# A change to a kernel

A Trainium2 kernel in raw Bass. Each change is traced through the code before it is run; then its result is given, and at the end why.

## The inputs

From the reference program:

~~~python
D_MODEL = 1024
BATCH = 1
SEQ = 1024
DEPTH = 2
DEC_BATCH = 1
DEC_SEQ = 32
PAST_LEN = 512
CHUNK = 64
QBLK = 128
PLE_DIM = 256
ROPE_THETA = 500000.0
EPS = 1e-6
NEG_INF = -1e30
A_HEADS = 8
A_DH = 64
A_WIDTH = A_HEADS * 2 * A_DH
A_ROT = A_DH // 4
B_HEADS = 16
B_DH = 64
B_WIDTH = B_HEADS * B_DH
N_A = (DEPTH + 1) // 2
N_B = DEPTH // 2
kernel_name = 'hybrid_diffattn_stickbreak_stream_step'
_drawn_inputs = setup_inputs
def setup_inputs(seed: int = 0) -> dict:
    key = jax.random.key(seed)
    ks = jax.random.split(key, 24)
    f32 = jnp.float32
    def nrm(k, shape, scale=1.0):
        return jax.random.normal(k, shape, f32) * scale
    return {
        'x_prompt': nrm(ks[0], (BATCH, SEQ, D_MODEL)),
        'x_sample': nrm(ks[1], (DEC_BATCH, DEC_SEQ, D_MODEL)),
        'cache_a_k': nrm(ks[2], (N_A, DEC_BATCH, PAST_LEN, A_HEADS, 2, A_DH)),
        'cache_a_v': nrm(ks[3], (N_A, DEC_BATCH, PAST_LEN, A_HEADS, 2 * A_DH)),
        'cache_b_k': nrm(ks[4], (N_B, DEC_BATCH, PAST_LEN, B_HEADS, B_DH)),
        'cache_b_v': nrm(ks[5], (N_B, DEC_BATCH, PAST_LEN, B_HEADS, B_DH)),
        'p_prompt': nrm(ks[6], (DEPTH, BATCH, SEQ, PLE_DIM)),
        'p_sample': nrm(ks[7], (DEPTH, DEC_BATCH, DEC_SEQ, PLE_DIM)),
        'a_norm_g': 1.0 + nrm(ks[8], (N_A, D_MODEL), 0.02),
        'a_w_in': nrm(ks[9], (N_A, D_MODEL, 4 * A_WIDTH), D_MODEL ** -0.5),
        'a_lam_q1': nrm(ks[10], (N_A, A_DH), 0.1),
        'a_lam_k1': nrm(ks[11], (N_A, A_DH), 0.1),
        'a_lam_q2': nrm(ks[12], (N_A, A_DH), 0.1),
        'a_lam_k2': nrm(ks[13], (N_A, A_DH), 0.1),
        'a_subln_g': 1.0 + nrm(ks[14], (N_A, 2 * A_DH), 0.02),
        'a_w_out': nrm(ks[15], (N_A, A_WIDTH, D_MODEL), A_WIDTH ** -0.5),
        'b_norm_g': 1.0 + nrm(ks[16], (N_B, D_MODEL), 0.02),
        'b_w_in': nrm(ks[17], (N_B, D_MODEL, 4 * B_WIDTH), D_MODEL ** -0.5),
        'b_w_out': nrm(ks[18], (N_B, B_WIDTH, D_MODEL), B_WIDTH ** -0.5),
        'ple_w_proj': nrm(ks[19], (DEPTH, PLE_DIM, D_MODEL), PLE_DIM ** -0.5),
        'ple_w_gate': nrm(ks[20], (DEPTH, D_MODEL, D_MODEL), D_MODEL ** -0.5),
        'final_norm_g': 1.0 + nrm(ks[21], (D_MODEL,), 0.02),
    }
def setup_inputs(seed=0):
    import zlib
    import numpy as np
    out = dict(_drawn_inputs(seed))
    spreads = {}
    factors = {'a_norm_g': 2.985,
     'a_lam_q1': 8.0,
     'a_subln_g': 7.198,
     'b_norm_g': 8.066,
     'final_norm_g': 7.545,
     'cache_a_v': 2.882,
     'cache_b_k': 2.742,
     'a_lam_q2': 3.006}
    for name, (base, spread) in spreads.items():
        noise = np.random.default_rng([zlib.crc32(name.encode()), seed]).standard_normal(out[name].shape)
        drawn = base * np.exp(spread * noise) if base else spread * noise
        out[name] = __import__('jax').numpy.asarray(drawn.astype(out[name].dtype))
    for name, factor in factors.items():
        out[name] = (out[name] * factor).astype(out[name].dtype)
    return out
~~~

## The kernel

This version passes the check below. Parts that the changes do not touch are left out, as marked.

~~~python
import math
from contextlib import ExitStack
import numpy as np
import concourse.bass as bass
from concourse import mybir
F32 = mybir.dt.float32
F32R = mybir.dt.float32r
ACT = mybir.ActivationFunctionType
ALU = mybir.AluOpType
AX = mybir.AxisListType
P = 128
D = 1024
KT = D // P
SEQ, DEC, PAST = 1024, 32, 512
# ... lines 15 to 18 left out
DH = 64
# ... lines 20 to 25 left out
QC = 512
# ... lines 27 to 29 left out
CHUNKS = [(0, QC), (QC, QC), (SEQ, DEC)]
GC = ROWS // 3
GATES = [(c * GC, GC) for c in range(3)]
GATED = (2, 3, 3)
TILES = [(t, P) for t in range(NT)] + [(NT, DEC)]
OUT_SLOTS = STAGES * QC // D
CREDIT = 1
class Count:
    def __init__(self, per, r):
        self.per, self.r, self.seen = per, r, {}
    def nth(self, x, k):
        return self.r * self.per[x] + k + CREDIT
    def before(self, x):
        return self.nth(x, 0)
    def all(self, x):
        return self.nth(x, self.per[x])
    def next(self, x):
        self.seen[x] = self.seen.get(x, 0) + 1
        return self.nth(x, self.seen[x])
def semaphores(nc, ctx, name, per):
    made = {x: nc.alloc_semaphore(f"{name}_{x}") for x in per}
    sems = list(made.values())
# ... lines 52 to 56 left out
def start_credits(eng, S):
    for sem in S.values():
# ... lines 59 to 62 left out
        last = pe.matmul(out, x, y, start=start and n == 0, stop=stop and n == 2, **kw)
# ... lines 64 to 66 left out
def norm_phase(nc, top, name, x_in, gain, ident, h, w_in, stage):
    with ExitStack() as ctx:
        sb = lambda n, s, dt=F32: ctx.enter_context(nc.sbuf_tensor(f"{name}_{n}", s, dt))
# ... lines 70 to 79 left out
        S = semaphores(nc, ctx, name, per)
# ... lines 81 to 84 left out
        def rounds(eng, front, back=None):
            def pair(i, last):
                for u in range(2):
                    front(Count(per, i + u), 2 * i + u + 1, 1 - u, DEC if last and u else P)
                    if back:
                        back(Count(per, i), 2 * i + u, u, P)
# ... lines 91 to 108 left out
        def _(act):
            act.preload_act_table_set("natural_log_exp_and_others")
            act.wait_ge(S["fill"], 1 + 1)
            def statistics(at, t, u, n):
                act.wait_ge(S[loaded[u]], at.nth(loaded[u], 16))
                act.activation(sq[0:n, :], xt[0:n, u, :], ACT.Square,
                               accum_out=ss[0:n, u:u + 1]).then_inc(S["sum"], 1)
                act.wait_ge(S["sum"], at.nth("sum", u + 1))
                act.activation(ss[0:n, u:u + 1], ss[0:n, u:u + 1], ACT.Ln, scale=1.0 / D,
                               bias=eps[0:n, 0:1]).then_inc(S["log"], 1)
                act.wait_ge(S["log"], at.nth("log", u + 1))
                act.activation(rstd[0:n, u:u + 1], ss[0:n, u:u + 1], ACT.Exp,
                               scale=-0.5).then_inc(S["rstd"], 1)
            def high(at, t, u, n):
                act.wait_ge(S["turned"], at.nth("turned", u + 1))
                act.activation(h[0][:, :, bass.ds(t * P, n)], ps[:, u, :, 0:n], ACT.Copy).then_inc(S["high"], 1)
            rounds(act, statistics, high)
        @block.vector
        def _(dve):
# ... lines 128 to 130 left out
            def scale(at, t, u, n):
                dve.wait_ge(S["rstd"], at.nth("rstd", u + 1))
                if after_first(t):
                    dve.wait_ge(S["low"], at.nth("low", u - 1))
                dve.scalar_tensor_tensor(out=hn[0:n, u, :], in0=xt[0:n, u, :], scalar=rstd[0:n, u:u + 1],
                                         in1=gb[0:n, :], op0=ALU.mult, op1=ALU.mult).then_inc(S["h"], 1)
            def low(at, t, u, n):
                dve.wait_ge(S["high"], at.nth("high", u + 1))
                cols = bass.ds(t * P, n)
                dve.tensor_tensor(h[1][:, :, cols], ps[:, u, :, 0:n], h[0][:, :, cols].bitcast(F32),
                                  ALU.subtract).then_inc(S["low"], 1)
# ... lines 142 to 144 left out
        def _(pe):
            def turn(at, t, u, n):
                pe.wait_ge(S["h"], at.nth("h", u + 1))
                if after_first(t):
                    pe.wait_ge(S["low"], at.nth("low", u - 1))
# ... lines 150 to 153 left out
def attention_layer(nc, top, name, h, w_in, k_past, v_past, k_out, v_out, o_dram, w_out, consts, stage, core):
    ident = consts["ident"]
    with ExitStack() as ctx:
        sb = lambda n, s, dt=F32: ctx.enter_context(nc.sbuf_tensor(f"{name}_{n}", s, dt))
        pb = lambda n, s: ctx.enter_context(nc.psum_tensor(f"{name}_{n}", s, F32))
# ... lines 159 to 167 left out
        pj = pb("pj", [P, 3, 512])
        acc = pb("acc", [P, 512])
        sc = pb("sc", [P, 4, 512])
# ... lines 171 to 176 left out
        table.update(out_high=0, out_low=0, **{f"out_loaded{k}": 0 for k in range(KT)})
        table.update(core.TABLE)
        S = semaphores(nc, ctx, name, table)
        rows_ready = core.ROWS
        B = dict(tok=tok, qk=qk, kpt=kpt, vp=vp, gate=gate, gtmp=gtmp, o=o, pj=pj, acc=acc, sc=sc,
                 ident=ident, **core.memory(sb))
# ... lines 183 to 190 left out
        def out_raw(k):
            slot = k % OUT_SLOTS
# ... lines 193 to 196 left out
        def split_w_low(dve, g, k):
            dve.wait_ge(S["w_high"], Count(table, g).nth("w_high", k + 1))
            dve.tensor_tensor(w[1][:, k, :], stage[:, k % STAGES, :], w[0][:, k, :].bitcast(F32),
                              ALU.subtract).then_inc(S["w_low"], 1)
        @block.sync
        def _(sp):
# ... lines 203 to 206 left out
            def body(r, more):
                at = Count(table, r)
                sp.wait_ge(S["pv"], at.before("pv"))
                sp.wait_ge(S["turned_high"], at.before("turned_high"))
# ... lines 211 to 228 left out
                for c in core.STORED:
                    c0, cn = CHUNKS[c]
                    sp.wait_ge(S["o_ready"], at.next("o_ready"))
                    sp.dma_start(o_dram[bass.ds(r, 1), :, c0:c0 + cn].rearrange("o p n -> p (o n)"),
                                 o[:, c0:c0 + cn]).then_inc(S[f"o_stored{c}"], 16)
# ... lines 234 to 250 left out
        def _(act):
# ... lines 252 to 255 left out
            def body(r, more):
                at = Count(table, r)
                act.wait_ge(S["tok_stored"], at.before("tok_stored"))
                act.wait_ge(S["pv"], at.before("pv"))
# ... lines 260 to 267 left out
                def gate_raw(c):
                    c0, cn = GATES[c]
                    act.wait_ge(S["g_ready"], at.next("g_ready"))
                    act.wait_ge(S["o_ready"], at.before("o_ready"))
                    act.activation(gate[:, c0:c0 + cn], pj[:, core.GATE_BANK[c], 0:cn], ACT.Copy).then_inc(S["g_raw"], 1)
                def gate_log(c):
                    g = gtmp[:, c % 2, 0:GC]
                    act.wait_ge(S["g_clamped"], at.next("g_clamped"))
                    act.activation(g, g, ACT.Exp, scale=-1.0).then_inc(S["g_exp"], 1)
                    act.wait_ge(S["g_exp"], at.next("g_exp"))
                    act.activation(g, g, ACT.Ln, bias=1.0).then_inc(S["g_log"], 1)
                def gate_sigmoid(c):
                    g = gtmp[:, c % 2, 0:GC]
                    act.wait_ge(S["g_soft"], at.next("g_soft"))
                    act.activation(g, g, ACT.Exp, scale=-1.0).then_inc(S["g_sig"], 1)
                for t, n in TILES:
                    act.wait_ge(S["pj_tok"], at.next("pj_tok"))
                    act.activation(tok[0:n, t, 0:P], pj[0:n, t % 2, 0:P], ACT.Copy, scale=DH ** -0.5)
                    act.activation(tok[0:n, t, P:], pj[0:n, t % 2, P:3 * P], ACT.Copy).then_inc(S["tok_ready"], 1)
# ... lines 287 to 305 left out
        def _(dve):
# ... lines 307 to 317 left out
            def body(r, more):
                at = Count(table, r)
                def turned_low(n):
# ... lines 321 to 327 left out
                    dve.tensor_tensor(out, src, sub.bitcast(F32), ALU.subtract).then_inc(S["turned_low"], 1)
                def gate_clamp(c):
                    c0, cn = GATES[c]
# ... lines 331 to 335 left out
                def gate_soft(c):
                    c0, cn = GATES[c]
# ... lines 338 to 343 left out
                def next_weights(k):
                    if more:
                        split_w_low(dve, r + 1, k)
                    else:
                        dve.wait_ge(S["out_high"], k + 1 + 1)
                        dve.tensor_tensor(out_weights(h, 1, k), out_raw(k), out_weights(h, 0, k).bitcast(F32),
                                          ALU.subtract).then_inc(S["out_low"], 1)
# ... lines 351 to 353 left out
        def _(pool):
            pool.wait_ge(S["fill"], 1 + 1)
            def body(r, more):
                at = Count(table, r)
                def gate_product(c):
                    c0, cn = GATES[c]
                    g = gate[:, c0:c0 + cn]
                    pool.wait_ge(S["g_sig"], at.next("g_sig"))
                    pool.tensor_tensor(g, g, gtmp[:, c % 2, 0:cn], ALU.mult).then_inc(S["g_done"], 1)
# ... lines 363 to 365 left out
        def _(pe):
            pe.wait_ge(S["fill"], 1 + 1)
            def body(r, more):
                at = Count(table, r)
                pe.wait_ge(S["w_low"], at.all("w_low"))
                pe.wait_ge(S[core.PJ_LEFT], at.before(core.PJ_LEFT))
# ... lines 372 to 378 left out
                def turn(n):
                    if n == 0:
                        pe.wait_ge(S["o_ready"], at.before("o_ready"))
                    if n >= TURN_BANKS:
                        pe.wait_ge(S["turned_low"], at.nth("turned_low", n - TURN_BANKS + 1))
                    bank = turned_bank(n)
# ... lines 385 to 401 left out
                def gate_project(c):
                    c0, cn = GATES[c]
                    if c == 0:
                        pe.wait_ge(S[core.G_LEFT], at.before(core.G_LEFT))
# ... lines 406 to 418 left out
class DifferentialAttention:
    UNITS = [(qb * P, P, (qb + 1) * P) for qb in range(NT)] + [(SEQ, DEC, PAST + DEC)]
# ... lines 421 to 424 left out
    TABLE = dict(rope=9, pool_link=9, scores=18, neg_max=18, probs=18, weights=9, w_turned=14, moved=14,
# ... lines 426 to 428 left out
    def memory(self, sb):
        return dict(p=([sb(f"p{u}0", [P, SEQ]) for u in range(3)], [sb(f"p{u}1", [P, SEQ]) for u in range(2)]),
                    wt=sb("wt", [P, NT, QC]), wt_sample=sb("wt_sample", [P, PB + 1, DEC]), mean=sb("mean", [P, P]), eps=sb("eps", [P, 1]),
                    mx=sb("mx", [P, 2, 2]), nm=sb("nm", [P, 2, 2]), sums=sb("sums", [P, 2, 2]),
# ... lines 433 to 443 left out
    def scores_of(self, u, c, B):
        q0, n, nk = self.UNITS[u]
        first = self.bank_of(u) * 512
        return B["sc"][0:n, 2 * c:2 * c + 2, :].rearrange("p a n -> p (a n)")[:, first:first + nk]
# ... lines 448 to 451 left out
    def sums_bank(c, B):
        return B["sc"][:, 0, :] if c == 2 else B["acc"][:, :]
    @staticmethod
    def var_bank(c, B):
        return B["sc"][:, 1, :] if c == 2 else B["pj"][:, 2, :]
    def gpsimd(self, pool, at, S, B, gate_product):
        tok, ra = B["tok"], B["ra"]
        for t, n in TILES:
            pool.wait_ge(S["tok_ready"], at.next("tok_ready"))
            pool.wait_ge(S["rope"], at.nth("rope", t))
            x = tok[0:n, t, 0:2 * P].rearrange("p (c d) -> p c d", d=DH)
            xc, xs = ra[0:n, 0], ra[0:n, 1]
            pool.tensor_tensor(xc, x[:, :, 0:16], self.cos[0:n, t], ALU.mult)
            pool.tensor_tensor(xs, x[:, :, 0:16], self.sin[0:n, t], ALU.mult).then_inc(S["pool_link"], 1)
            pool.wait_ge(S["pool_link"], at.next("pool_link"))
            pool.tensor_tensor(x[:, :, 0:8], xc[:, :, 0:8], xs[:, :, 8:16], ALU.subtract)
            pool.tensor_tensor(x[:, :, 8:16], xc[:, :, 8:16], xs[:, :, 0:8], ALU.add).then_inc(S["rope"], 1)
        for c in range(3):
            gate_product(c)
    def tensor(self, pe, at, S, B, gate_project):
        sc, pj, acc, wt, p = B["sc"], B["pj"], B["acc"], B["wt"], B["p"]
        ring = [0]
        def score(u, c):
            q0, n, nk = self.UNITS[u]
# ... lines 476 to 479 left out
            else:
                pe.wait_ge(S["probs"], at.before("probs"))
# ... lines 482 to 484 left out
            f = slice(c * DH, (c + 1) * DH)
# ... lines 486 to 488 left out
            for rhs, k, kn in keys:
                last = three(pe, sc[0:n, 2 * c + self.bank_of(u) + k // 512, k % 512:k % 512 + kn],
                             [x[f, 0, q0:q0 + n] for x in B["qk"]], rhs, True, True)
            last.then_inc(S["scores"], 1)
        def turn_weights(u):
            q0, n, nk = self.UNITS[u]
            pe.wait_ge(S["weights"], at.nth("weights", u + 1))
            for k0, nb, rows in self.groups_of(u):
# ... lines 497 to 500 left out
                bank = pj[0:rows, ring[0] % 2, 0:nb * n].rearrange("p (b n) -> p b n", n=n)
                for b in range(nb):
                    k = (k0 + b) * P
                    last = pe.transpose(bank[:, b, :], p[0][u % 3][0:n, k:k + rows], B["ident"][0:n, 0:n])
                last.then_inc(S["w_turned"], 1)
                ring[0] += 1
        def values(c):
            c0, cn = CHUNKS[c]
            if c == 0:
                pe.wait_ge(S["turned_low"], at.all("turned_low"))
                pe.wait_ge(S["o_ready"], at.before("o_ready"))
            elif c == 1:
                pe.wait_ge(S["o_ready"], at.nth("o_ready", 1))
            else:
                pe.wait_ge(S["probs"], at.all("probs"))
            pe.wait_ge(S["moved"], at.nth("moved", sum(len(self.groups_of(u)) for u in range({0: 4, 1: 8, 2: 9}[c]))))
            out = self.sums_bank(c, B)
            if c == 2:
                for b in range(PB):
                    pe.matmul(out[:, 0:cn], B["vp"][:, b, :], B["wt_sample"][:, b, :], start=b == 0, stop=False)
                last = pe.matmul(out[:, 0:cn], B["tok"][0:DEC, NT, 2 * P:], B["wt_sample"][0:DEC, PB, :],
                                 start=False, stop=True)
            else:
                blocks = 4 * (c + 1)
                for b in range(blocks):
                    q = max(0, b * P - c0)
                    last = pe.matmul(out[:, q:], B["tok"][:, b, 2 * P:], wt[:, b, q:],
                                     start=b == 0, stop=b == blocks - 1)
            last.then_inc(S["pv"], 1)
        def variance(c):
            cn = CHUNKS[c][1]
# ... lines 532 to 536 left out
            pe.matmul(self.var_bank(c, B)[:, 0:cn], B["mean"][:, :], B["gtmp"][:, c % 2, 0:cn], start=True,
                      stop=True).then_inc(S["var"], 1)
        for u in range(NT + 1):
            for c in range(2):
                score(u, c)
            if u - 3 in self.CHUNK_END:
                values(self.CHUNK_END[u - 3])
# ... lines 544 to 550 left out
        values(1)
        turn_weights(NT)
        values(2)
        variance(1)
        variance(2)
    def scalar(self, act, at, S, B, next_weights, gate):
        p, sc, wt = B["p"], B["sc"], B["wt"]
        gate_raw, gate_log, gate_sigmoid = gate
        ring = [0]
        def probs(u, c):
            q0, n, nk = self.UNITS[u]
            if u >= 3:
                act.wait_ge(S["w_turned"], at.nth("w_turned", sum(len(self.groups_of(x)) for x in range(u - 2))))
            act.wait_ge(S["neg_max"], at.next("neg_max"))
            act.activation(p[c][u % (3 - c)][0:n, 0:nk], self.scores_of(u, c, B),
                                  ACT.Exp, bias=B["nm"][0:n, u % 2, c:c + 1],
                                  accum_out=B["sums"][0:n, u % 2, c:c + 1]).then_inc(S["probs"], 1)
        def move(u):
            q0, n, nk = self.UNITS[u]
            if u == 4:
                act.wait_ge(S["pv"], at.nth("pv", 1))
            off = q0 % QC
            for k0, nb, rows in self.groups_of(u):
                act.wait_ge(S["w_turned"], at.next("w_turned"))
                bank = B["pj"][0:rows, ring[0] % 2, 0:nb * n].rearrange("p (b n) -> p b n", n=n)
                out = B["wt_sample"][0:rows, k0:k0 + nb, :] if u == NT else wt[0:rows, k0:k0 + nb, off:off + n]
                act.activation(out, bank, ACT.Copy).then_inc(S["moved"], 1)
                ring[0] += 1
        def square(c):
            cn = CHUNKS[c][1]
            act.wait_ge(S["pv"], at.next("pv"))
            act.wait_ge(S["g_done"], at.all("g_done"))
            act.activation(B["gtmp"][:, c % 2, 0:cn], self.sums_bank(c, B)[:, 0:cn], ACT.Square).then_inc(S["squared"], 1)
        def norm(c):
            c0, cn = CHUNKS[c]
            act.wait_ge(S["var"], at.next("var"))
            act.wait_ge(S[f"o_stored{c}"], at.before(f"o_stored{c}"))
            r = B["o"][:, c0:c0 + cn]
            act.activation(r, self.var_bank(c, B)[:, 0:cn], ACT.Ln, bias=B["eps"][:, 0:1]).then_inc(S["log"], 1)
            act.wait_ge(S["log"], at.next("log"))
            act.activation(r, r, ACT.Exp, scale=-0.5).then_inc(S["rstd"], 1)
# ... lines 592 to 620 left out
    def vector(self, dve, at, S, B, next_weights, gate):
        sc, p, mx, nm, sums = B["sc"], B["p"], B["mx"], B["nm"], B["sums"]
        def maxima(u, c):
            q0, n, nk = self.UNITS[u]
# ... lines 625 to 631 left out
            dve.tensor_scalar(nm[0:n, u % 2, c:c + 1], mx[0:n, u % 2, c:c + 1], -1.0, None, ALU.mult).then_inc(S["neg_max"], 1)
        def combine(u):
            q0, n, nk = self.UNITS[u]
            dve.wait_ge(S["probs"], at.next("probs"))
            dve.wait_ge(S["probs"], at.next("probs"))
            s, a, b = sums[0:n, u % 2], p[0][u % 3][0:n, 0:nk], p[1][u % 2][0:n, 0:nk]
            dve.reciprocal(s, s).then_inc(S["dve_link"], 1)
            dve.wait_ge(S["dve_link"], at.next("dve_link"))
            dve.tensor_scalar(s[:, 1:2], s[:, 1:2], self.neg_lam[0:n, 0:1], None, ALU.mult).then_inc(S["dve_link"], 1)
            dve.wait_ge(S["dve_link"], at.next("dve_link"))
            dve.tensor_scalar(b, b, s[:, 1:2], None, ALU.mult).then_inc(S["dve_link"], 1)
            dve.wait_ge(S["dve_link"], at.next("dve_link"))
            dve.scalar_tensor_tensor(out=a, in0=a, scalar=s[:, 0:1], in1=b, op0=ALU.mult, op1=ALU.add).then_inc(S["weights"], 1)
        def finish(c):
            c0, cn = CHUNKS[c]
            out = B["o"][:, c0:c0 + cn]
            dve.wait_ge(S["rstd"], at.next("rstd"))
            dve.wait_ge(S["g_done"], at.nth("g_done", GATED[c]))
            dve.tensor_tensor(out, self.sums_bank(c, B)[:, 0:cn], out, ALU.mult).then_inc(S["dve_link"], 1)
            dve.wait_ge(S["dve_link"], at.next("dve_link"))
            dve.scalar_tensor_tensor(out=out, in0=out, scalar=self.gain[:, 0:1],
                                            in1=B["gate"][:, c0:c0 + cn], op0=ALU.mult, op1=ALU.mult).then_inc(S["o_ready"], 1)
# ... lines 654 to 671 left out
        combine(NT)
        next_weights(KT - 2)
        next_weights(KT - 1)
        finish(1)
        finish(2)
class StickBreaking:
    UNITS = ([(0, b, hd) for b in range(4) for hd in range(2)] + [(2, 0, 0)]
             + [(1, b, hd) for b in range(8) for hd in range(2)])
    N = len(UNITS)
    PAIRS = [(0, b) for b in range(4)] + [(2, 0)] + [(1, b) for b in range(8)]
    NP = len(PAIRS)
    BANKS = 3
    WEIGHTS_AT = range(3, 11)
    SB = PB + 1
    SN = SB * DEC
    ROWS, PJ_LEFT, G_LEFT = "tok_ready", "pv", "keep"
# ... lines 688 to 705 stand in the diff
    def units(self, i):
        c, b = self.PAIRS[i]
        return [s for s, x in enumerate(self.UNITS) if x[0:2] == (c, b)]
    def pair(self, s):
        return self.PAIRS.index(self.UNITS[s][0:2])
    def through(self, i):
        return self.units(i)[-1] + 1
    def carried(self, i):
        return sum(c < 2 and b > 0 for c, b in self.PAIRS[0:i + 1])
    def added(self, i):
        return sum(c < 2 for c, b in self.PAIRS[0:i + 1])
    def span(self, c, b):
        q = max(0, b * P - c * QC)
        return q, QC - q, b >= 4 * c
    def views(self, s, B):
        c, b, hd = self.UNITS[s]
# ... lines 722 to 733 stand in the diff
        def scores(i):
            c, b = self.PAIRS[i]
            q = 0 if c == 2 else self.span(c, b)[0]
            if i >= self.BANKS:
                pe.wait_ge(S["a"], at.nth("a", self.through(i - self.BANKS)))
            else:
                pe.wait_ge(S["a"], at.before("a"))
            if i == 0:
                pe.wait_ge(S["turned_low"], at.nth("turned_low", NT + 1))
            if i == 2:
                pe.wait_ge(S["g_raw"], at.all("g_raw"))
            if c == 2:
                pe.wait_ge(S["turned_low"], at.all("turned_low"))
                s = self.units(i)[0]
                for b in range(self.SB):
                    for hd in range(2):
                        f = slice(hd * DH, (hd + 1) * DH)
                        keys = [x[f, b * P:(b + 1) * P] for x in B["kpt"]] if b < PB else [x[f, 1, SEQ:] for x in qk]
                        last = three(pe, self.views(s, B)[0][:, hd, b * DEC:(b + 1) * DEC], keys,
                                     [x[f, 0, SEQ:ROWS] for x in qk], b == 0, True, skip_group_check=True)
                last.then_inc(S["z"], 1)
                return
            high, low = qk
            for n, (x, y) in enumerate(((high, high), (low, high), (high, low))):
                for s in self.units(i):
                    hd = self.UNITS[s][2]
                    f = slice(hd * DH, (hd + 1) * DH)
                    last = pe.matmul(self.bank(s, B)[:, q:], x[f, 1, b * P:(b + 1) * P],
                                     y[f, 0, c * QC + q:(c + 1) * QC], start=n == 0, stop=n == 2,
                                     skip_group_check=True)
                    if n == 2:
                        last.then_inc(S["z"], 1)
        def after(s):
# ... lines 767 to 774 stand in the diff
                    last = pe.matmul(slot[:, hd, :], tri[:, :], sp[:, hd, :], **add)
# ... lines 776 to 782 stand in the diff
            n = self.carried(i)
            if n == 1:
                pe.wait_ge(S["g_raw"], at.nth("g_raw", 1))
# ... lines 786 to 795 stand in the diff
            pe.wait_ge(S["a"], at.nth("a", self.through(i)))
            if i == 0:
                pe.wait_ge(S["turned_low"], at.all("turned_low"))
                pe.wait_ge(S["o_ready"], at.before("o_ready"))
            elif self.PAIRS[i - 1][0] == 2:
                pe.wait_ge(S["o_ready"], at.nth("o_ready", 2))
            else:
                pe.wait_ge(S["added"], at.nth("added", self.added(i - 1)))
            if c == 2:
                a = B["a"][self.units(i)[0] % 4]
                for b in range(self.SB):
                    for hd in range(2):
                        f = slice(hd * DH, (hd + 1) * DH)
                        v = B["vp"][:, b, f] if b < PB else B["tok"][:, NT, 2 * P + hd * DH:2 * P + (hd + 1) * DH]
                        col = hd * self.SN + b * DEC
                        last = pe.matmul(acc[f, 0:DEC], v, a[:, col:col + DEC], start=b == 0,
                                         stop=b == PB, skip_group_check=True)
            else:
                q = self.span(c, b)[0]
                for s in self.units(i):
                    hd = self.UNITS[s][2]
                    last = pe.matmul(acc[hd * DH:(hd + 1) * DH, q:], B["tok"][:, b, 2 * P + hd * DH:2 * P + (hd + 1) * DH],
                                     B["a"][s % 4][:, q:], start=True, stop=True, skip_group_check=True)
            last.then_inc(S["pv"], 1)
        gate_project(1)
        gate_project(2)
# ... lines 822 to 834 stand in the diff
            m = self.views(s, B)[1]
            act.wait_ge(S["clamped"], at.next("clamped"))
            act.activation(m, m, ACT.Exp).then_inc(S["exp"], 1)
        def log(s):
            m = self.views(s, B)[1]
            act.wait_ge(S["exp"], at.next("exp"))
            act.activation(m, m, ACT.Ln, bias=1.0).then_inc(S["log"], 1)
        def weights(s):
            slot, _, _, a = self.views(s, B)
            act.wait_ge(S["after"], at.next("after"))
            if s >= 4:
                act.wait_ge(S["pv"], at.nth("pv", self.pair(s - 4) + 1))
            act.activation(a, slot, ACT.Exp).then_inc(S["a"], 1)
        def keep(i):
            n = self.carried(i)
            q = self.span(*self.PAIRS[i])[0]
            act.wait_ge(S["sums"], at.next("sums"))
            if n > 2:
                act.wait_ge(S["scaled"], at.nth("scaled", n - 2))
            else:
                act.wait_ge(S["scaled"], at.before("scaled"))
            act.activation(B["keep"][n % 2][:, q:], B["pj"][:, 2, q:], ACT.Exp).then_inc(S["keep"], 1)
# ... lines 857 to 862 left out
        for i in range(self.NP + 1):
            if i < self.NP:
                for s in self.units(i):
                    exp(s)
                for s in self.units(i):
                    log(s)
# ... lines 869 to 872 left out
            if i >= 1:
                for s in self.units(i - 1):
                    weights(s)
                if self.PAIRS[i - 1][1] > 0:
                    keep(i - 1)
            if i in self.WEIGHTS_AT:
                next_weights(self.WEIGHTS_AT.index(i))
    def vector(self, dve, at, S, B, next_weights, gate):
        strict, strict_sample = self.masks["strict"], self.masks["strict_sample"]
        gate_clamp, gate_soft = gate
        o, acc = B["o"], B["acc"]
        def clamp(s):
            slot, m, _, _ = self.views(s, B)
            dve.wait_ge(S["z"], at.next("z"))
            if s >= 3:
                dve.wait_ge(S["soft"], at.nth("soft", s - 2))
            else:
                dve.wait_ge(S["soft"], at.before("soft"))
            dve.tensor_scalar(m, slot, SOFT_MAX, None, ALU.min).then_inc(S["clamped"], 1)
        def softplus(s):
# ... lines 893 to 904 stand in the diff
            elif c < 2:
                ins.then_inc(S["dve_link"], 1)
                dve.wait_ge(S["dve_link"], at.next("dve_link"))
                dve.tensor_tensor(sp[:, 0:P], sp[:, 0:P], strict[:, :], ALU.mult).then_inc(S["soft"], 1)
            else:
                ins.then_inc(S["dve_link"], 1)
                dve.wait_ge(S["dve_link"], at.next("dve_link"))
                new = sp[:, :, PB * DEC:]
                dve.tensor_tensor(new, new, strict_sample[:, :, :], ALU.mult).then_inc(S["dve_link"], 1)
                dve.wait_ge(S["dve_link"], at.next("dve_link"))
                rs = B["rs"]
                dve.tensor_copy(rs[:, :, PB - 1, :], new).then_inc(S["dve_link"], 1)
                dve.wait_ge(S["dve_link"], at.next("dve_link"))
                for b in reversed(range(PB - 1)):
                    ins = dve.tensor_tensor(rs[:, :, b, :], rs[:, :, b + 1, :], sp[:, :, (b + 1) * DEC:(b + 2) * DEC],
                                            ALU.add)
                    if b:
                        ins.then_inc(S["dve_link"], 1)
# ... lines 923 to 928 stand in the diff
            dve.wait_ge(S["pv"], at.next("pv"))
            gated = B["gate"][:, c0:c0 + cn]
            if c == 2:
                dve.wait_ge(S["g_done"], at.nth("g_done", GATED[c]))
                dve.wait_ge(S[f"o_stored{c}"], at.before(f"o_stored{c}"))
                dve.tensor_tensor(o[:, c0:], acc[:, 0:cn], gated, ALU.mult).then_inc(S["o_ready"], 1)
                return
            q = self.span(c, b)[0]
            if b == 0:
                dve.wait_ge(S[f"o_stored{c}"], at.before(f"o_stored{c}"))
                dve.tensor_copy(o[:, c0:c0 + cn], acc[:, :]).then_inc(S["added"], 1)
                return
            dve.wait_ge(S["scaled"], at.next("scaled"))
            out = o[:, c0 + q:c0 + cn]
            dve.tensor_tensor(out, acc[:, q:], out, ALU.add).then_inc(S["added"], 1)
            if b == 4 * c + 3:
                dve.wait_ge(S["added"], at.nth("added", self.added(i)))
                dve.wait_ge(S["g_done"], at.nth("g_done", GATED[c]))
                out = o[:, c0:c0 + cn]
                dve.tensor_tensor(out, out, gated, ALU.mult).then_inc(S["o_ready"], 1)
        gate_clamp(0)
        gate_soft(0)
        gate_clamp(1)
        gate_soft(1)
        gate_clamp(2)
        for i in range(self.NP + 2):
            if i < self.NP:
                for s in self.units(i):
# ... lines 957 to 962 stand in the diff
                add(i - 2)
# ... lines 964 to 980 stand in the diff
        sb = lambda n, s, dt=F32: ctx.enter_context(nc.sbuf_tensor(f"{name}_{n}", s, dt))
        pb = lambda n, s: ctx.enter_context(nc.psum_tensor(f"{name}_{n}", s, F32))
        NW = PT + KT
        TILE_0_AT = 3
        w = [sb("w_high", [P, NW, D], F32R), sb("w_low", [P, NW, D], F32R)]
        stage = sb("stage", [P, 2, D])
        xt, x1, xo, sig = sb("xt", [P, D]), sb("x1", [P, D]), sb("xo", [P, D]), sb("sig", [P, D])
        pt = sb("pt", [P, PLE])
        if final_gain is not None:
            gb, yo = sb("gb", [P, D]), sb("yo", [P, D])
            ss, rstd, eps = sb("ss", [P, 1]), sb("rstd", [P, 1]), sb("eps", [P, 1])
        ot = sb("ot", [P, KT, P])
        os_ = [sb("o_high", [P, KT, P], F32R), sb("o_low", [P, KT, P], F32R)]
        xs = [sb("x_high", [P, KT, P], F32R), sb("x_low", [P, KT, P], F32R)]
        ps_ = [sb("p_high", [P, PT, P], F32R), sb("p_low", [P, PT, P], F32R)]
        y, xtr, gt, pp = (pb(n, [P, 2, 512]) for n in ("y", "xtr", "gt", "pp"))
        flat = lambda b, n: b[0:n, :, :].rearrange("p a n -> p (a n)")
        per = dict(
            w_even=16, w_odd=16, w_high=NW, w_low=NW, o_loaded=16, x_loaded=16, p_loaded=16, o_high=1,
            o_low=1, y=1, x1=1, p_turned=1, turned=1, p_high=1, p_low=1, x_high=1, x_low=1, mixed=1, clamped=1, exp=1,
            log=1, soft=1, sig=1, copied=1,
            x_out=1, stored=16, link=1, gain=16, sum=1, square_log=1, rstd=1, normed=1, fill=1)
        S = semaphores(nc, ctx, name, per)
# ... lines 1004 to 1012 left out
        def _(sp):
# ... lines 1014 to 1029 left out
            for k, src in enumerate(blocks):
# ... lines 1031 to 1043 left out
        def _(act):
# ... lines 1045 to 1050 left out
            def sigmoid(t, n):
                v = sig[0:n, :]
                act.wait_ge(S["clamped"], done("clamped", t))
                act.activation(v, v, ACT.Exp, scale=-1.0).then_inc(S["exp"], 1)
                act.wait_ge(S["exp"], done("exp", t))
                act.activation(v, v, ACT.Ln, bias=1.0).then_inc(S["log"], 1)
                act.wait_ge(S["soft"], done("soft", t))
                act.activation(v, v, ACT.Exp, scale=-1.0).then_inc(S["sig"], 1)
# ... lines 1059 to 1061 left out
            def statistics(t, n):
                act.wait_ge(S["x_out"], done("x_out", t))
                act.wait_ge(S["stored"], done("stored", t - 1))
                act.activation(yo[0:n, :], xo[0:n, :], ACT.Square, accum_out=ss[0:n, :]).then_inc(S["sum"], 1)
                act.wait_ge(S["sum"], done("sum", t))
                act.activation(ss[0:n, :], ss[0:n, :], ACT.Ln, scale=1.0 / D,
                               bias=eps[0:n, 0:1]).then_inc(S["square_log"], 1)
                act.wait_ge(S["square_log"], done("square_log", t))
                act.activation(rstd[0:n, :], ss[0:n, :], ACT.Exp, scale=-0.5).then_inc(S["rstd"], 1)
# ... lines 1071 to 1073 left out
            def tile(t, n, first=False, last=False):
# ... lines 1075 to 1082 left out
                if not first:
# ... lines 1084 to 1094 left out
            for k in range(NW):
                act.wait_ge(S["w_odd" if k % 2 else "w_even"], 16 * (k // 2 + 1) + 1)
                act.activation(w[0][:, k, :], stage[:, k % 2, :], ACT.Copy).then_inc(S["w_high"], 1)
                if k == TILE_0_AT:
                    tile(0, P, first=True)
# ... lines 1100 to 1111 left out
        def _(dve):
# ... lines 1113 to 1116 left out
            def o_low(t, n):
                dve.wait_ge(S["o_high"], done("o_high", t))
                dve.tensor_tensor(os_[1][:, :, 0:n], ot[:, :, 0:n], os_[0][:, :, 0:n].bitcast(F32),
                                  ALU.subtract).then_inc(S["o_low"], 1)
            def residual(t, n):
# ... lines 1122 to 1124 left out
                dve.tensor_tensor(x1[0:n, :], xt[0:n, :], flat(y, n), ALU.add).then_inc(S["x1"], 1)
            def finish(t, n):
# ... lines 1127 to 1130 left out
                dve.tensor_scalar(v, flat(gt, n), -SOFT_MAX, None, ALU.max).then_inc(S["clamped"], 1)
                dve.wait_ge(S["log"], done("log", t))
                dve.scalar_tensor_tensor(out=v, in0=flat(gt, n), scalar=-1.0, in1=v, op0=ALU.mult,
                                         op1=ALU.max).then_inc(S["soft"], 1)
                dve.wait_ge(S["sig"], done("sig", t))
                dve.tensor_tensor(v, flat(pp, n), v, ALU.mult).then_inc(S["link"], 1)
                dve.wait_ge(S["link"], at.next("link"))
                dve.wait_ge(S["copied"], done("copied", t))
                dve.tensor_tensor(xo[0:n, :], xo[0:n, :], v, ALU.add).then_inc(S["x_out"], 1)
                if final_gain is not None:
                    dve.wait_ge(S["rstd"], done("rstd", t))
                    dve.wait_ge(S["gain"], 16 + 1)
                    dve.scalar_tensor_tensor(out=yo[0:n, :], in0=xo[0:n, :], scalar=rstd[0:n, 0:1], in1=gb[0:n, :],
                                             op0=ALU.mult, op1=ALU.mult).then_inc(S["normed"], 1)
            def x_low(t, n):
                dve.wait_ge(S["p_high"], done("p_high", t))
                dve.tensor_tensor(ps_[1][:, :, 0:n], y[:, 0, 0:2 * P].rearrange("p (k n) -> p k n", n=P)[:, :, 0:n],
                                  ps_[0][:, :, 0:n].bitcast(F32), ALU.subtract).then_inc(S["p_low"], 1)
                dve.wait_ge(S["x_high"], done("x_high", t))
                dve.tensor_tensor(xs[1][:, :, 0:n], xtr[:, :, :].rearrange("p a (k n) -> p (a k) n", n=P)[:, :, 0:n],
                                  xs[0][:, :, 0:n].bitcast(F32), ALU.subtract).then_inc(S["x_low"], 1)
            def tile(t, n, first=False, last=False):
# ... lines 1153 to 1156 left out
                if not first:
                    finish(t - 1, P)
            o_low(0, P)
            for k in range(NW):
                dve.wait_ge(S["w_high"], k + 1 + 1)
                dve.tensor_tensor(w[1][:, k, :], stage[:, k % 2, :], w[0][:, k, :].bitcast(F32),
                                  ALU.subtract).then_inc(S["w_low"], 1)
                if k == TILE_0_AT:
                    tile(0, P, first=True)
# ... lines 1166 to 1171 left out
        def _(pe):
            def product(out, n, parts, weights, blocks, split_first=None):
                for half in range(2):
                    for k in range(blocks):
                        if split_first is not None and half == 0:
                            pe.wait_ge(S["w_low"], split_first + k + 1 + 1)
                        last = three(pe, out[0:n, half, :], [x[:, k, 0:n] for x in parts],
                                     [weights(part, k)[:, half * 512:(half + 1) * 512] for part in range(2)],
                                     k == 0, k == blocks - 1)
                return last
            w_proj_block = lambda part, k: w[part][:, k, :]
            w_gate_block = lambda part, k: w[part][:, PT + k, :]
            def out_product(t, n):
                pe.wait_ge(S["o_low"], done("o_low", t))
                pe.wait_ge(S["p_low"], done("p_low", t - 1))
                product(y, n, os_, lambda part, k: out_weights(h, part, k), KT).then_inc(S["y"], 1)
            def mix(t, n, first=False):
                pe.wait_ge(S["x_low"], done("x_low", t))
                pe.wait_ge(S["x_out"], done("x_out", t - 1))
                product(pp, n, ps_, w_proj_block, PT, 0 if first else None)
                product(gt, n, xs, w_gate_block, KT, PT if first else None).then_inc(S["mixed"], 1)
# ... lines 1193 to 1205 left out
            mix(0, P, first=True)
# ... lines 1207 to 1215 left out
def start_phase(nc, top, tables, lams, sub_gain, neg_lam, gain):
    lam_init = 0.8 - 0.6 * math.exp(-0.3 * 0)
    with ExitStack() as ctx:
        sb = lambda n, s: ctx.enter_context(nc.sbuf_tensor(f"lam_{n}", s, F32))
        rows, prod, dots = sb("rows", [P, 4, DH]), sb("prod", [P, 2, DH]), sb("dots", [P, 2])
        loaded, step, es, placed = (top.enter_context(nc.semaphore(f"lam_{n}"))
                                    for n in ("loaded", "step", "exp", "placed"))
        block = ctx.enter_context(nc.Block())
        @block.sync
        def _(sp):
            for n, row in enumerate(lams):
                sp.dma_start(rows[:, n, :], row.to_broadcast([P, DH])).then_inc(loaded, 16)
# ... lines 1228 to 1237 left out
        def _(dve):
            dve.wait_ge(loaded, 80)
            dve.tensor_scalar(gain[:, :], gain[:, :], 1.0 - lam_init, None, ALU.mult)
            dve.tensor_tensor(prod[:, :, :], rows[:, 0::2, :], rows[:, 1::2, :], ALU.mult).then_inc(step, 1)
# ... lines 1242 to 1245 left out
def build(nc, A, out):
    y, ak, av, bk, bv = out
    top = ExitStack()
    with top:
# ... lines 1250 to 1253 left out
        masks = {n: top.enter_context(nc.sbuf_tensor(n, s, F32)) for n, s in
                 (("neg_tri", [P, P]), ("neg_ones", [P, P]), ("strict", [P, P]), ("strict_sample", [P, 2, DEC]))}
        h = [top.enter_context(nc.sbuf_tensor(f"h_{n}", [P, KT, ROWS], F32R)) for n in ("high", "low")]
# ... lines 1257 to 1277 left out
def constants():
    half, theta = DH // 8, 500000.0
# ... lines 1280 to 1284 left out
    wide = lambda a: np.ascontiguousarray(
# ... lines 1286 to 1323 left out
~~~

## The check

Each version is built for the chip and then run in the instruction-level simulator with its race detector on. The run must end, and the outputs must be finite and agree with the reference within bounds. A version can fail by a data race, a semaphore race, a deadlock, NaN or inf, wrong values, a read of memory that it has not written, or a refusal by the build. The simulator fills memory that was never written with NaN and refuses most reads of bytes that still belong to an earlier tile. The race detector takes semaphore waits and drains, with what follows from them, as order. Queue order serves between TensorE's matmuls and transposes, except in the row-tile case below; on another engine it does not order a compute instruction's write after an earlier compute instruction's read, whatever the distance. It also counts as data races, when nothing orders them, two engines on one PSUM bank and 32-partition quadrant, reads included; two matmuls from different row tiles of one tiling mode into one bank and quadrant; and two Pool instructions in which different Q7 cores both read or both write the same 16 partitions, the cores being counted from each operand's start partition. A wait on an engine's compute instruction covers its earlier compute instructions. Most reads of SBUF or PSUM bytes last written under another tensor's name are refused, padding included.

## Change 1, to the kernel above

~~~diff
--- before.py
+++ after.py
@@ -688,18 +688,26 @@
     GATE_BANK, STORED, PV = (2, 1, 0), (0, 2, 1), 13
     CARRIED = sum(c < 2 and b > 0 for c, b in PAIRS)
     DIAG = sum(c < 2 and b >= 4 * c for c, b, _ in UNITS)
-    TABLE = dict(z=N, clamped=N, exp=N, log=N, soft=N, after=N, a=N, sums=CARRIED, keep=CARRIED, scaled=CARRIED,
+    TABLE = dict(z=N, clamped=N, exp=N, log=N, soft=N, high=N - 1, low=N - 1, after=N, a=N, sums=CARRIED, keep=CARRIED, scaled=CARRIED,
                  added=NP - 1, dve_link=DIAG + 5)
     def __init__(self, masks):
         self.masks = masks
     def memory(self, sb):
-        return dict(m=[sb(f"m{i}", [P, QC]) for i in range(3)], s=[sb(f"s{i}", [P, QC]) for i in range(4)],
+        return dict(m=[sb(f"m{i}", [P, QC]) for i in range(3)], s=[sb(f"s{i}", [P, QC]) for i in range(3)],
+                    sh=[sb(f"s_high{i}", [P, QC], F32R) for i in range(4)],
+                    sl=[sb(f"s_low{i}", [P, QC], F32R) for i in range(4)],
+                    tri=sb("tri", [P, P], F32R), half=sb("half", [P, 2, P], F32R),
                     a=[sb(f"a{i}", [P, QC]) for i in range(4)], keep=[sb(f"keep{i}", [P, QC]) for i in range(2)],
                     rs=sb("rs", [P, 2, PB, DEC]), hide=sb("hide", [P, P], F32R),
                     unit=sb("unit", [P, P], F32R))
     def prepare(self, dve, B):
         dve.tensor_scalar(B["hide"][:, :], self.masks["strict"][:, :], -1.0, -NEG, ALU.add, ALU.mult)
         dve.tensor_copy(B["unit"][:, :], B["ident"][:, :])
+        dve.tensor_copy(B["tri"][:, :], self.masks["neg_tri"][:, :])
+        for hd in range(2):
+            f = slice(hd * DH, (hd + 1) * DH)
+            dve.memset(B["half"][:, hd, f].bitcast(F32), -1.0)
+            dve.memset(B["half"][:, 1 - hd, f].bitcast(F32), 0.0)
     @staticmethod
     def gate_free(pe, at, S, c):
         pe.wait_ge(S["tok_ready"], at.nth("tok_ready", NT - 1 + c))
@@ -722,12 +730,18 @@
         if c == 2:
             first = 2 * (self.pair(s) % self.BANKS)
             wide = lambda x: x[:, 0:2 * self.SN].rearrange("p (h n) -> p h n", h=2)
-            return B["sc"][:, first:first + 2, 0:self.SN], wide(B["m"][s % 3]), wide(B["s"][s % 4]), wide(B["a"][s % 4])
+            return B["sc"][:, first:first + 2, 0:self.SN], wide(B["m"][s % 3]), wide(B["s"][s % 3]), wide(B["a"][s % 4])
         q = self.span(c, b)[0]
-        return tuple(x[:, q:] for x in (self.bank(s, B), B["m"][s % 3], B["s"][s % 4], B["a"][s % 4]))
+        return tuple(x[:, q:] for x in (self.bank(s, B), B["m"][s % 3], B["s"][s % 3], B["a"][s % 4]))
     def bank(self, s, B):
         slot = 2 * (self.pair(s) % self.BANKS) + self.UNITS[s][2]
         return B["sc"][:, slot, :] if slot < 4 else B["pj"][:, slot - 4, :]
+    def split_before(self, s):
+        return sum(x[0] < 2 for x in self.UNITS[0:s])
+    def halves(self, s, B):
+        q = self.span(*self.UNITS[s][0:2])[0]
+        n = self.split_before(s)
+        return B["sh"][n % 4][:, q:], B["sl"][n % 4][:, q:]
     def tensor(self, pe, at, S, B, gate_project):
         sc, acc, qk = B["sc"], B["acc"], B["qk"]
         tri, ones = self.masks["neg_tri"], self.masks["neg_ones"]
@@ -767,8 +781,8 @@
             c, b, hd = self.UNITS[s]
             slot, _, sp, _ = self.views(s, B)
             add = dict(start=False, stop=True, skip_group_check=True)
-            pe.wait_ge(S["soft"], at.nth("soft", s + 1))
             if c == 2:
+                pe.wait_ge(S["soft"], at.nth("soft", s + 1))
                 for hd in range(2):
                     pe.matmul(slot[:, hd, PB * DEC:], B["unit"][:, :], B["hide"][:, 0:DEC], **add)
                     pe.matmul(slot[:, hd, 0:PB * DEC], ones[:, :], B["rs"][:, hd].rearrange("p b n -> p (b n)"), **add)
@@ -776,7 +790,9 @@
             else:
                 if self.span(c, b)[2]:
                     pe.matmul(slot[:, 0:P], B["unit"][:, :], B["hide"][:, :], **add)
-                last = pe.matmul(slot, tri[:, :], sp, **add)
+                pe.wait_ge(S["low"], at.nth("low", self.split_before(s) + 1))
+                for part in self.halves(s, B):
+                    last = pe.matmul(slot, B["tri"][:, :], part, **add)
             last.then_inc(S["after"], 1)
         def column_sums(i):
             c, b = self.PAIRS[i]
@@ -786,10 +802,9 @@
             else:
                 pe.wait_ge(S["keep"], at.nth("keep", n - 1))
             q = self.span(c, b)[0]
-            for s in self.units(i):
-                hd = self.UNITS[s][2]
-                last = pe.matmul(B["pj"][hd * DH:(hd + 1) * DH, 2, q:], ones[:, 0:DH], self.views(s, B)[2],
-                                 start=True, stop=True, skip_group_check=True)
+            for hd, s in enumerate(self.units(i)):
+                for k, part in enumerate(self.halves(s, B)):
+                    last = pe.matmul(B["pj"][:, 2, q:], B["half"][:, hd, :], part, start=hd + k == 0, stop=hd + k == 2)
             last.then_inc(S["sums"], 1)
         def values(i):
             c, b = self.PAIRS[i]
@@ -822,13 +837,13 @@
         for i in range(self.NP + 2):
             if i < self.NP:
                 scores(i)
+            if i >= 2:
+                values(i - 2)
             if 1 <= i <= self.NP:
                 for s in self.units(i - 1):
                     after(s)
                 if 0 < self.PAIRS[i - 1][1]:
                     column_sums(i - 1)
-            if i >= 2:
-                values(i - 2)
     def scalar(self, act, at, S, B, next_weights, gate):
         gate_raw, gate_log, gate_sigmoid = gate
         def exp(s):
@@ -893,12 +908,11 @@
             c, b, _ = self.UNITS[s]
             slot, m, sp, _ = self.views(s, B)
             dve.wait_ge(S["log"], at.next("log"))
-            if s >= 4:
-                dve.wait_ge(S["after"], at.nth("after", s - 3))
-                dve.wait_ge(S["sums"], at.nth("sums", self.carried(self.pair(s - 4))))
+            if s >= 3:
+                dve.wait_ge(S["low"], at.nth("low", self.split_before(s - 2)))
             else:
+                dve.wait_ge(S["low"], at.before("low"))
                 dve.wait_ge(S["after"], at.before("after"))
-                dve.wait_ge(S["sums"], at.before("sums"))
             ins = dve.tensor_tensor(sp, slot, m, ALU.max)
             if c < 2 and not self.span(c, b)[2]:
                 ins.then_inc(S["soft"], 1)
@@ -923,6 +937,17 @@
                         dve.wait_ge(S["dve_link"], at.next("dve_link"))
                     else:
                         ins.then_inc(S["soft"], 1)
+        def high(s):
+            n = self.split_before(s)
+            if n >= 4:
+                old = [x for x in range(s) if self.UNITS[x][0] < 2][n - 4]
+                dve.wait_ge(S["after"], at.nth("after", old + 1))
+                dve.wait_ge(S["sums"], at.nth("sums", self.carried(self.pair(old))))
+            else:
+                dve.wait_ge(S["after"], at.before("after"))
+                dve.wait_ge(S["sums"], at.before("sums"))
+            dve.wait_ge(S["soft"], at.nth("soft", s + 1))
+            dve.tensor_copy(self.halves(s, B)[0], self.views(s, B)[2]).then_inc(S["high"], 1)
         def add(i):
             c, b = self.PAIRS[i]
             c0, cn = CHUNKS[c]
@@ -957,6 +982,8 @@
                     clamp(s)
                 for s in self.units(i):
                     softplus(s)
+                    if self.UNITS[s][0] < 2:
+                        high(s)
             if i == 0:
                 gate_soft(2)
             if i >= 2:
@@ -964,17 +991,28 @@
             if i in self.WEIGHTS_AT:
                 next_weights(self.WEIGHTS_AT.index(i))
     def gpsimd(self, pool, at, S, B, gate_product):
+        def low(i):
+            for s in self.units(i):
+                high, out = self.halves(s, B)
+                pool.wait_ge(S["high"], at.next("high"))
+                pool.tensor_tensor(out, self.views(s, B)[2], high.bitcast(F32), ALU.subtract).then_inc(S["low"], 1)
+        def scale(i):
+            c, b = self.PAIRS[i]
+            c0, cn = CHUNKS[c]
+            q = self.span(c, b)[0]
+            n = self.carried(i)
+            pool.wait_ge(S["keep"], at.nth("keep", n))
+            pool.wait_ge(S["added"], at.nth("added", self.added(i - 1)))
+            out = B["o"][:, c0 + q:c0 + cn]
+            pool.tensor_tensor(out, out, B["keep"][n % 2][:, q:], ALU.mult).then_inc(S["scaled"], 1)
         for c in range(3):
             gate_product(c)
-        for i, (c, b) in enumerate(self.PAIRS):
-            if b > 0:
-                c0, cn = CHUNKS[c]
-                q = self.span(c, b)[0]
-                n = self.carried(i)
-                pool.wait_ge(S["keep"], at.nth("keep", n))
-                pool.wait_ge(S["added"], at.nth("added", self.added(i - 1)))
-                out = B["o"][:, c0 + q:c0 + cn]
-                pool.tensor_tensor(out, out, B["keep"][n % 2][:, q:], ALU.mult).then_inc(S["scaled"], 1)
+        for i in range(self.NP):
+            if self.PAIRS[i][0] < 2:
+                low(i)
+            if i > 0 and self.PAIRS[i - 1][1] > 0:
+                scale(i - 1)
+        scale(self.NP - 1)
 def mix_phase(nc, top, name, x_in, x_out, o_dram, p_in, w_gate, w_proj, ident, h,
               final_gain=None):
     with ExitStack() as ctx:
~~~

### Trace

1. The hunks in order:
 - TABLE gains `high=N - 1, low=N - 1`.
 - memory: `s` goes from four buffers to three; new F32R `sh` x4, `sl` x4, `tri`, `half`.
 - prepare: fills `tri` and `half` on VectorE.
 - views: the `s` index becomes `s % 3`. New `split_before` and `halves`.
 - after: waits on `low`, then two F32R matmuls with `tri`; `soft` is awaited only for c == 2.
 - column_sums: four full-width matmuls with `half` into `pj[:, 2, q:]`.
 - tensor loop: `values(i - 2)` moves ahead of `after`/`column_sums`.
 - softplus: guards become `low` instead of `after`/`sums`. New `high` on VectorE.
 - gpsimd: `low` on Pool, interleaved with `scale`.

2. Counts. UNITS has 8 + 1 + 16 = 25 entries, N = 25. Units with c < 2 number 24 = N - 1, so `high` and `low` at 24 match one increment per such unit. `split_before(8)` = 8 (the sample unit), `split_before(9)` = 8. CARRIED is 3 + 7 = 10, and `scale` still runs ten times: i = 1..3 through `scale(i - 1)` at i = 2, 3, 4, pairs 6..11 at i = 7..12, and pair 12 by the trailing call. At i = 5, PAIRS[4] = (2,0) has b = 0, and at i = 6 PAIRS[5] = (1,0) has b = 0. The count holds. DIAG is 8 + 8 = 16; `dve_link` is untouched.

3. Space. Per partition, `s` falls by 2048 B, `sh` and `sl` add 16384 B, `tri` 512 B, `half` 1024 B: about 15.5 KiB growth. The rest of the allocations stand in omitted lines, so no total can be formed.

4. Operand `half`: the memset goes through `.bitcast(F32)` on an F32R tensor. Does an F32R matmul need rounded producers? -1.0 and 0.0 are exact in any format. Whether a builder check looks at the producer's output dtype is not something the Trainium skill says. Bytes: hd = 0 writes columns 0:64 of plane 0 to -1 and columns 0:64 of plane 1 to 0; hd = 1 writes columns 64:128 of plane 1 to -1 and of plane 0 to 0. All 256 columns are written. `tri` is copied with an F32R output. Both are masks of -1 and 0 by name.

5. Are prepare's writes ordered before PE reads? `hide` and `unit` come from the same function; its callers are in omitted lines. The PE's first use of `tri` waits on `low`, which follows Pool, which follows `high` on VectorE, later on VectorE than prepare if prepare runs there. The check lets a wait on an engine's compute instruction cover its earlier compute instructions, so the chain closes it. The `neg_tri` read by prepare depends on the omitted load.

6. Does a later prepare write race? It runs once by its position as setup; a per-round call is not shown.

7. `after(s)` for c < 2. `hide` matmul runs into `slot[:, 0:P]` before any wait. Previously `soft` was awaited first. VectorE reads `slot` twice: `clamp` (`tensor_scalar(m, slot, ...)`) and `softplus` (`tensor_tensor(sp, slot, m, ALU.max)`). Is a PE write now unordered against those reads? For i = 1 the queue is `scores(0)`, `scores(1)`, then `after(0)`. UNITS[0] = (0,0,0), span(0,0) = (0, 512, True), so the mask matmul is issued:
 `pe.matmul(slot[:, 0:P], B["unit"][:, :], B["hide"][:, :], **add)`
 followed by `pe.wait_ge(S["low"], ...)`. What PE waited for before it: `scores(1)` waits `a` at before, i == 1 nothing more. `scores(2)` has not been issued at i = 1. So nothing before this matmul in round 0 depends on `clamped`, `soft`, `high` or `low` of unit 0.

8. Could another wait close it? `gate_project` calls and `gate_free` precede the loop; `gate_project(1)` and `gate_project(2)` stand ahead. `scores(0)`'s `turned_low` waits and the `g_raw` waits come from VectorE and ScalarE work on other data. `z` for unit 0 is incremented by PE itself in `scores(0)`, and `clamp(0)` can only begin after it. Therefore every wait PE has passed before the mask matmul either predates `z` or is unrelated to `softplus(0)`. The moved `values(i - 2)` needs i >= 2, so it contributes nothing at i = 1.

9. The bank: slot 2 * (0 % 3) + 0 = 0, `sc[:, 0, :]`, all four quadrants. VectorE's `clamp(0)` waits `z`, reads that bank; `softplus(0)` waits `log`, which needs two ScalarE passes, then reads it again. Meanwhile PE, needing only to finish `scores(1)`, writes the same bank, columns 0:128. The Trainium skill's PSUM page states that a TensorE write and a VectorE read of one bank and quadrant at once is a collision. Semantically the scores could also receive NEG entries before `clamp`, though the strict mask would hide that.

10. Was the wait really lost? The removed line is `pe.wait_ge(S["soft"], at.nth("soft", s + 1))` at the top; it now sits only under `if c == 2`. For c < 2 the replacement `low` wait lies below the `hide` matmul. So diagonal units, 0..7 and 17..24 (b = 4..7 of c = 1), have the `hide` matmul above that wait, and unit 0 is exposed. For unit 1 the mask matmul follows `low` of unit 0, which covers VectorE at least up to `high(0)`; VectorE order per trip is `clamp(0)`, `clamp(1)`, `softplus(0)`, `high(0)`, `softplus(1)`.

11. The remaining places. `s` reuse: `softplus(s)` waits `low` at split_before(s - 2), covering unit s - 3 and its `high` copy. For s = 11, split_before(9) = 8: the sample's reader is PE's `after(8)` on `sp` of unit 8, slot 8 % 3 = 2, the same slot as s = 11.

12. Does anything order `softplus(11)` after `after(8)`? `clamp(11)` needs `z` of unit 11 (pair 6); `scores(6)` is issued at i = 6, after `after(8)` at i = 5 on PE in order, and `z` is incremented by later matmuls. That closes it. `m` reuse still follows `soft`.

13. `sh`/`sl` reuse: `high` waits `after` and `sums` of the unit four splits back, and Pool's `low` follows `high`, so both halves are free. The last-round values are covered by `before`.

14. column_sums: matmuls are indexed (0,0), (0,1), (1,0), (1,1); `stop=hd + k == 2` fires on the last, `start` only on the first. Both accumulate into one bank with full M = 128 and disjoint weight columns, a correct sum. Its `low` waits come from `after` of both units.

15. Deadlock: Pool's `low(i)` waits on `high` and precedes `scale(i - 1)`; VectorE at trip i does softplus and `high` for i before `add(i - 2)`, and `add(i - 2)` needs `scaled` for that pair, from Pool trip i - 1. `values(i - 2)` before `after` waits `a`, produced from the earlier `after`. No cycle appears.

16. Weighing: the early mask matmul is unordered against VectorE's reads of the same bank from the first pair of round 0, and it is met before any output is compared. Forecast: a data race on PSUM bank `sc` slot 0, PE write against VectorE read. Wrong values would come second, since the detector reports first.

Verdict before the run: it fails with a data race (chance of passing: 4 in 100).

### Result

The version failed with a data race.

~~~text
PsumBankConflict: PSUM bank conflict (core 0): DVE READ(lb_sc) and the earlier PE WRITE(lb_sc) both use PSUM bank 4, partitions 0-31, and nothing orders them: the earlier instruction is PE instruction #5169 and engine DVE is only synchronized with PE instructions through #5161.
Prior Instruction I-7300 :  PE Matmult out=[dt.float32@lb_sc_set:[[2048, 128], [1, 128]]] in=[dt.float32r@lb_hide_set:[[128, 128], [1, 128]], dt.float32r@lb_unit_set:[[128, 128], [1, 128]]] start_tensor_calc=False stop_tensor_calc=True tile_size=(128, 128) tile_position=(0, 0) 
Current Instruction I-5652 : DVE TensorScalarPtr wait:S[lb_soft]>=R[DVE_tmp_5649] out=[dt.float32@lb_m0_set:[[512, 128], [1, 512]]] in=[dt.float32@lb_sc_set:[[2048, 128], [1, 512]], 40] op0=AluOpType.min reverse0=False op1=AluOpType.bypass reverse1=False apply_transpose=False is_tensor_scalar_addr=False is_scalar_tensor_tensor=False is_tensor_tensor_scan=False negate_second_output=False  update:S[lb_clamped]++1
~~~

## Trying a fix

Steps 7 to 10 found this fault. PE #5169 is unit 0's 128-column `lb_hide` matmul into `lb_sc`; DVE, synchronized only through #5161, is `clamp(0)`, reading 512 columns of bank 4 into `lb_m0`. The `low` wait must stand above the mask matmul, which cures every diagonal unit.

~~~diff
--- before.py
+++ after.py
@@ -789,7 +789,7 @@
                     last = pe.matmul(slot[:, hd, :], tri[:, :], sp[:, hd, :], **add)
             else:
+                pe.wait_ge(S["low"], at.nth("low", self.split_before(s) + 1))
                 if self.span(c, b)[2]:
                     pe.matmul(slot[:, 0:P], B["unit"][:, :], B["hide"][:, :], **add)
-                pe.wait_ge(S["low"], at.nth("low", self.split_before(s) + 1))
                 for part in self.halves(s, B):
                     last = pe.matmul(slot, B["tri"][:, :], part, **add)
~~~

The wait for `low` of unit s implies `high(s)`, which waited for `soft` of s, so both VectorE reads of the bank precede the mask matmul. No count or allocation changes. No new cycle arises, since the next matmul needed that wait anyway. The remaining risk is a hidden fault: the F32 memset of `half`, the precision of the split, or Pool's `gate_product` calls ahead of `low(0)`, whose producers partly stand in left-out lines. The recounted reuses of `s`, `sh` and `sl` hold. Chance of passing: 86 in 100.

The patched version passed the check.

The run confirms that the lifted `low` wait cures the race; it was not run on a chip. The cause's "must stand above the mask matmul" is too strong: `soft` of the same unit already follows both VectorE reads. The mask matmul now also waits for `high` and Pool's `low`, more order than it needs, and gives up its overlap with them. A wait for `soft` of the unit above the mask matmul, with the `low` wait left where change 1 put it, would give the missing order as well.

## Why change 1 failed

The check decides it: two engines on one PSUM bank and quadrant need an order. Before the change the `soft` wait at the top of `after` gave it, since `soft` follows both VectorE reads.

On a chip. The Trainium skill's page "PSUM — Partial Sum Buffer" says a TensorE write beside a VectorE read of one bank and quadrant raises `PSUM_COLLISION` and can return wrong data. Whether the two overlap in time there is not run.

The trace in hindsight. The forecast was right. Steps 7 to 9 decided it and hold: the `soft` wait was gone from the mask matmul, and step 9 named slot 0 with `clamp(0)`.

Step 1 is false in "guards become `low` instead of `after`/`sums`": the else branch keeps `dve.wait_ge(S["after"], at.before("after"))`; only the `sums` guard is gone there. The other numbers recount: 24 for `high` and `low`, ten `scale` calls, 15.5 KiB, units 17 to 24.

The patched version settles the doubts about `half` in step 4, reuse in steps 11 to 13 and deadlock in step 15 as far as this check goes. Steps 3, 5 and 6 rested partly on left-out lines.

To carry over. When a wait at the top of a function is moved into a branch or replaced by a later one, check every instruction left above the new wait, above all a matmul into a PSUM bank that VectorE still has to read.
